# A change to a kernel

A Trainium2 kernel in raw Bass. Each change is traced through the code before it is run; then its result is given, and at the end why.

## The inputs

From the reference program:

~~~python
D_MODEL = 2048
BATCH = 1
SEQ = 256
DEPTH = 2
CHUNK = 64
HEAD_DIM = 64
ROPE_THETA = 10000.0
EPS = 1e-6
NEG_INF = -1e30
A_HEADS = 8
A_BACK = 8
REL_CLIP = 128
A_WIDTH = A_HEADS * HEAD_DIM
B_HEADS = 16
B_KV_HEADS = 2
B_GROUP = B_HEADS // B_KV_HEADS
WINDOW = 128
B_BACK = WINDOW // CHUNK - 1
B_WIDTH = B_HEADS * HEAD_DIM
B_KV_WIDTH = B_KV_HEADS * HEAD_DIM
C_HEADS = 4
C_DIM = HEAD_DIM
C_VDIM = 2 * HEAD_DIM
C_WIDTH = C_HEADS * C_VDIM
Q_BLOCK = 128
MIX_WIDTH = A_WIDTH + B_WIDTH + C_WIDTH
IN_COLS = [A_WIDTH, A_WIDTH, A_WIDTH, B_WIDTH, B_KV_WIDTH, B_KV_WIDTH, C_WIDTH, C_WIDTH, C_WIDTH]
IN_WIDTH = sum(IN_COLS)
D_FF = 4 * D_MODEL
kernel_name = "hybrid_chunk_streaming_encoder"
_drawn_inputs = setup_inputs
def setup_inputs(seed: int = 0) -> dict:
    key = jax.random.key(seed)
    ks = jax.random.split(key, 20)
    f32 = jnp.float32
    def nrm(k, shape, scale):
        return jax.random.normal(k, shape, f32) * scale
    def gain(k, shape):
        return 1.0 + 0.02 * jax.random.normal(k, shape, f32)
    L = DEPTH
    return {
        "x": jax.random.normal(ks[0], (BATCH, SEQ, D_MODEL), f32),
        "norm1_g": gain(ks[1], (L, D_MODEL)),
        "w_in": nrm(ks[2], (L, D_MODEL, IN_WIDTH), D_MODEL ** -0.5),
        "a_qnorm_g": gain(ks[3], (L, HEAD_DIM)),
        "a_knorm_g": gain(ks[4], (L, HEAD_DIM)),
        "a_rel_bias": nrm(ks[5], (L, A_HEADS, 2 * REL_CLIP + 1), 0.1),
        "b_qnorm_g": gain(ks[6], (L, HEAD_DIM)),
        "b_knorm_g": gain(ks[7], (L, HEAD_DIM)),
        "b_sinks": nrm(ks[8], (L, B_HEADS), 0.5),
        "c_qnorm_g": gain(ks[9], (L, C_DIM)),
        "c_knorm_g": gain(ks[10], (L, C_DIM)),
        "c_lambda_q1": nrm(ks[11], (L, C_DIM), 0.1),
        "c_lambda_k1": nrm(ks[12], (L, C_DIM), 0.1),
        "c_lambda_q2": nrm(ks[13], (L, C_DIM), 0.1),
        "c_lambda_k2": nrm(ks[14], (L, C_DIM), 0.1),
        "c_subln_g": gain(ks[15], (L, C_VDIM)),
        "w_out": nrm(ks[16], (L, MIX_WIDTH, D_MODEL), MIX_WIDTH ** -0.5),
        "norm2_g": gain(ks[17], (L, D_MODEL)),
        "w_up": nrm(ks[18], (L, D_MODEL, D_FF), D_MODEL ** -0.5),
        "w_down": nrm(ks[19], (L, D_FF, D_MODEL), D_FF ** -0.5),
    }
def setup_inputs(seed=0):
    import zlib
    import numpy as np
    out = dict(_drawn_inputs(seed))
    spreads = {}
    factors = {'norm1_g': 3.223,
     'a_qnorm_g': 8.0,
     'a_knorm_g': 8.0,
     'a_rel_bias': 6.883,
     'b_qnorm_g': 8.0,
     'b_knorm_g': 8.0,
     'b_sinks': 8.0,
     'c_qnorm_g': 5.85,
     'c_knorm_g': 5.398,
     'c_lambda_q1': 4.092,
     'c_lambda_q2': 3.028,
     'c_lambda_k2': 2.67,
     'c_subln_g': 6.217}
    for name, (base, spread) in spreads.items():
        noise = np.random.default_rng([zlib.crc32(name.encode()), seed]).standard_normal(out[name].shape)
        drawn = base * np.exp(spread * noise) if base else spread * noise
        out[name] = __import__('jax').numpy.asarray(drawn.astype(out[name].dtype))
    for name, factor in factors.items():
        out[name] = (out[name] * factor).astype(out[name].dtype)
    return out
~~~

## The kernel

This version passes the check below. Parts that the changes do not touch are left out, as marked.

~~~python
from contextlib import ExitStack
import concourse.bass as bass
import numpy as np
from concourse import mybir
F32 = mybir.dt.float32
F32R = mybir.dt.float32r
I32 = mybir.dt.int32
ALU = mybir.AluOpType
ACT = mybir.ActivationFunctionType
AX_X = mybir.AxisListType.X
P = 128
D = 2048
SEQ = 256
DEPTH = 2
CHUNK = 64
HD = 64
# ... lines 17 to 19 left out
KT = D // P
IN_W = 4352
D_FF = 4 * D
CW = 512
# ... lines 24 to 26 left out
PROJ = [("Cq", 2816, 512), ("Ck", 3328, 512), ("Cv", 3840, 512), ("Bkv", 2560, 256), ("Bq0", 1536, 512),
        ("Bq1", 2048, 512), ("Aq", 0, 512), ("Ak", 512, 512), ("Av", 1024, 512)]
NPROJ = len(PROJ)
UPC = 8
QK = [0, 1, 3, 4, 5, 6, 7]
ROPED = [0, 1, 3, 4, 5]
PU = NPROJ * UPC
PAIRS_CB, PAIRS_A = [6, 7, 2, 3, 4, 5], [0, 1]
OUT = ([(c, k) for c in (0, 1) for k in PAIRS_CB] + [(c, k) for k in PAIRS_A for c in (0, 1)]
       + [(c, k) for c in (2, 3) for k in PAIRS_CB + PAIRS_A])
OUT_LAST = {c: PU + max(i for i, u in enumerate(OUT) if u[0] == c) for c in range(4)}
UP0 = PU + len(OUT)
LOOP0 = UP0 + 32
LOOPS, LOOP_UNITS = 3, 64
DOWN3 = LOOP0 + LOOPS * LOOP_UNITS
UNITS = DOWN3 + 32
# ... lines 43 to 59 stand in the diff
POOL_SCALES = {61: 6, 69: 7}
JOBS = 32
# ... lines 62 to 74 left out
T_USE = {**{n + 3: ("x1", 5 + n) for n in range(3)}, 14: ("qk", 0, 0), 15: ("qk", 0, 1), 23: ("qk", 1, 0), 24: ("qk", 1, 1),
         39: ("qk", 3, 0), 46: ("qk", 4, 0), 47: ("qk", 4, 1), 53: ("qk", 5, 0), 55: ("qk", 5, 1), 57: ("mixC", 6),
         59: ("qk", 6, 0), 61: ("qk", 6, 1), 65: ("mixC", 7), 67: ("qk", 7, 0), 69: ("qk", 7, 1)}
# ... lines 78 to 87 stand in the diff
T_BEFORE = 6
PANEL_STEPS = [s for s in T_STEPS if T_USE[s][0] != "qk"]
PANEL_NUMBER = {s: n for n, s in enumerate(PANEL_STEPS)}
PANELS = len(PANEL_STEPS)
PANELS_BEFORE = 5
PANEL_OF_MIX = {T_USE[s][1]: n for n, s in enumerate(PANEL_STEPS) if T_USE[s][0] == "mixC"}
# ... lines 94 to 99 left out
STATS_EARLY = (56, 64)
EARLY_PANELS = [s for s in PANEL_STEPS if s < UPC]
# ... lines 102 to 108 stand in the diff
def sliding(j):
    return 8 <= j < 24
# ... lines 111 to 115 left out
BIG = 3.0e38
# ... lines 117 to 123 left out
def encoder(nc, x_in, norm1_g, w_in, a_qnorm_g, a_knorm_g, a_rel_bias, b_qnorm_g, b_knorm_g, b_sinks, c_qnorm_g,
            c_knorm_g, c_lambda_q1, c_lambda_k1, c_lambda_q2, c_lambda_k2, c_subln_g, w_out, norm2_g, w_up, w_down,
            consts, out):
    with ExitStack() as ctx:
        def sb(name, shape, dt=F32):
            return ctx.enter_context(nc.sbuf_tensor(name, shape, dt))
        def sem(name):
            return ctx.enter_context(nc.semaphore(name))
# ... lines 132 to 134 left out
        ht = [sb(f"ht_{h}", [P, KT, SEQ], F32R) for h in ("hi", "lo")]
# ... lines 136 to 141 left out
        with ExitStack() as mlp_only:
            def over(name, shape, dt=F32):
                return mlp_only.enter_context(nc.sbuf_tensor(name, shape, dt))
# ... lines 145 to 148 left out
            totals = over("totals", [P, 4, CW])
# ... lines 150 to 165 left out
        with ExitStack() as mlp_only:
            s_raw = mlp_only.enter_context(nc.sbuf_tensor("s_raw", [P, 2, 4, P], F32))
# ... lines 168 to 181 left out
        psum = ctx.enter_context(nc.psum_tensor("psum", [P, 8, CW], F32))
# ... lines 183 to 198 left out
        evicted = [sem("evicted0"), sem("evicted1")]
# ... lines 200 to 226 left out
        relu2 = sem("relu2")
        h_hi = sem("h_hi")
        h_done = sem("h_done")
# ... lines 230 to 241 left out
        stored = sem("stored")
        row0_done, row0_out = sem("row0_done"), sem("row0_out")
# ... lines 244 to 249 stand in the diff
        diag_ready, scale_ready, scale_copied = sem("diag_ready"), sem("scale_ready"), sem("scale_copied")
        H_CHUNKS = 16
        class Place:
            def __init__(self, l, i=None):
                self.l, self.i = l, i
            def at(self, per_layer, n, per_turn=0):
                v = self.l * per_layer + n
                return v if self.i is None else v + self.i * per_turn
            def unit(self, u):
                return self.at(UNITS, u, LOOP_UNITS)
            def evictions(self, chunk):
                p = chunk % 2
                return self.at(EVICTIONS[p], before(chunk, p) + 1, LOOP_EVICTIONS)
# ... lines 263 to 268 left out
        def has_own_lo(pl, u):
            return pl.unit(u) % UNITS in SUMMED_PAIR
# ... lines 271 to 280 stand in the diff
                elif kind == "up":
                    for q in range(4):
                        for k in range(UPC):
                            yield s, "up", q // 2, q, k, n
# ... lines 285 to 293 stand in the diff
            pl = Place(l)
            for s in range(UP0):
                do_mix(pl, s)
            for st in mlp_steps(UP0, ["up"]):
                do_mlp(pl, *st)
# ... lines 299 to 305 stand in the diff
                return s // UPC, s % UPC, PROJ[s // UPC][2]
            c, k = OUT[s - PU]
            return NPROJ + c, k, CW
        def bcast(ap, shape):
            return ap.to_broadcast(shape)
        def late_chunk(s, part, c, k, lag):
            if part == "up":
                if k == lag and c > 0:
                    return c - 1, (c - 1) + (0 if s < LOOP0 else 4)
                return None
            if c == 0 and k == lag:
                return 3, 3 if s < DOWN3 else 3 + 4 * LOOPS
            return None
        def late_count(pl, s):
# ... lines 320 to 326 stand in the diff
            at = pair_at(pl, u)
            if at is None or at[2] // 2 not in SEVEN:
                return None
            turn, d, m = at
            return m % 2, pl.l * SEVENS + (2 * turn + d) * len(SEVEN) + SEVEN.index(m // 2)
        def sevens_after(pl, d):
            return pl.l * SEVENS + (2 * pl.i + d + 1) * len(SEVEN)
# ... lines 334 to 343 stand in the diff
            step = blocks[1] - blocks[0] if len(blocks) > 1 else 1
            first = len(BLOCKS[0]) if b else 0
            return slice(8 * b + blocks[0], 8 * b + blocks[-1] + 1, step), slice(first, first + len(blocks)), len(blocks)
        def used(pl, s):
            return pl.l < DEPTH - 1 or s < DOWN3
# ... lines 349 to 353 left out
        def _(sp):
            def raw_is_free(pl, u):
                if is_summed(pl, u - RAWS):
                    sp.wait_ge(*lo_sum_of(pl, u - RAWS))
                    if has_own_lo(pl, u - RAWS):
                        sp.wait_ge(hi_ready, pl.unit(u - RAWS + 1))
                else:
                    sp.wait_ge(split_done, vector_splits(pl.unit(u - RAWS + 1)) + RAWS)
            def load(pl, u, w, width, offset, cols):
                raw_is_free(pl, u)
                sp.dma_start(raw_ring[:, u % RAWS, :, 0:cols],
                             bass.AP(w.tensor, offset, [[width, P], [P * width, 2], [1, cols]])).then_inc(raw_loaded[u % RAWS], 16)
# ... lines 366 to 368 left out
            def mix(pl, s):
                u = s + FIRST_LOADS
                if pl.l == 0 and s == 12:
                    sp.dma_start(const[:, CONST_MASK:ON_CHIP], bass.AP(consts.tensor, C_MASK, [[CONSTS, P], [CHUNK, 8], [1, 1]]), allow_slow_non_contiguous=True).then_inc(const_loaded, 16)
# ... lines 373 to 381 left out
                if s == 34:
                    sp.wait_ge(evicted[3 % 2], pl.evictions(3) + 1)
                    sp.dma_start(v_mid[0:CHUNK, :], v_b[CHUNK:P, 0, :]).then_inc(mid_loaded, 16)
                    sp.dma_start(v_mid[CHUNK:P, :], v_b[0:CHUNK, 1, :]).then_inc(mid_loaded, 16)
                if s == 36:
                    sp.wait_ge(ext_stored, 16)
                    at = pl.l * (8 * EXT) + 1 + CHUNK
                    sp.wait_ge(maxed, pl.at(JOBS, 1))
                    sp.dma_start(bias_t[0:CHUNK, :, CHUNK:SEQ],
                                 bass.AP(ext_dram.tensor, at, [[1, CHUNK], [EXT, 8], [1, SEQ - CHUNK]])).then_inc(bias_loaded, 16)
                    sp.dma_start(bias_t[CHUNK:P, :, :],
                                 bass.AP(ext_dram.tensor, at, [[1, CHUNK], [EXT, 8], [1, SEQ]])).then_inc(bias_loaded, 16)
            def load_up(pl, u, c, k):
                i = 0 if pl.i is None else pl.i
# ... lines 396 to 403 stand in the diff
                sp.dma_start(raw_ring[:, u % RAWS, :, :].rearrange("p j n -> p (j n)"),
                             bass.AP(w_down.tensor, pl.l * (D_FF * D) + row * D + d * 2 * CW, [[D, P], [1, 2 * CW]])).then_inc(raw_loaded[u % RAWS], 16)
            def mlp(pl, s, part, buf, c, k, n):
# ... lines 407 to 424 stand in the diff
            sp.dma_start(rows[R_G1:R_G1 + DEPTH * KT, :], norm1_g.rearrange("l (k p) -> (l k) p", p=P)).then_inc(g1_loaded, 16)
            for u in range(FIRST_LOADS):
                load_x(sp, u)
                load_proj(Place(0), u, 0)
            for l in range(DEPTH):
                layer_steps(sp, l, mix, mlp)
            for c in range(4):
                n = CHUNKS - 4 + c
                if c == 3:
                    sp.wait_ge(row0_out, 1)
                    sp.dma_start(out[0, 0:P, c * CW:(c + 1) * CW], x[:, 0, c * CW:(c + 1) * CW]).then_inc(stored, 16)
# ... lines 436 to 442 stand in the diff
        @block.tensor
        def _(pe):
# ... lines 445 to 449 left out
            def rows_unit(pl, u, src, kts, chunk, first, last, cols):
                slot, p, bank = u % AHEAD, chunk % 2, banks(chunk)
                if first and chunk:
                    pe.wait_ge(evicted[p], pl.evictions(chunk))
                if first and not chunk:
                    pe.wait_ge(maxed, pl.at(JOBS, 1))
                    pe.wait_ge(pt_copied, pl.at(FILLS, 1))
                pe.wait_ge(hi_ready, pl.unit(u + 1))
                final = pl.l == DEPTH - 1 and u == UNITS - 1
                tiles = [(j, kt, r) for j, kt in enumerate(kts) for r in range(RT)]
                for group in [[t for t in tiles if t[2] == r] for r in range(RT)] if final else [tiles]:
                    for j, kt, r in group:
                        for n, t in enumerate(src):
                            pe.matmul(bank[r][:, 0:cols], t[:, kt, r * P:(r + 1) * P], w_hi[:, slot, j, 0:cols],
                                      start=first and j == 0 and n == 0, stop=False, skip_group_check=True)
                    unit_is_split(pl, u)
                    for j, kt, r in group:
                        mm = pe.matmul(bank[r][:, 0:cols], src[0][:, kt, r * P:(r + 1) * P], w_lo[:, slot, j, 0:cols],
                                       start=False, stop=last and j == 1, skip_group_check=True)
                    if final and r == 0:
                        mm.then_inc(row0_done, 1)
                mm.then_inc(unit_done, 1)
            def up_unit(pl, u, k, chunk):
                slot, p, bank = u % AHEAD, chunk % 2, up_banks(chunk)
# ... lines 474 to 486 stand in the diff
                    mm = pe.matmul(bank[:, f, 0:SEQ], w_lo[:, w, j, f * P:(f + 1) * P], xt[0][:, kt, :], start=False,
                                   stop=kt == KT - 1, skip_group_check=True)
                mm.then_inc(unit_done, 1)
            def three(bank, a, w, first, hold=None):
                (a_hi, a_lo), (b_hi, b_lo) = a, w
                pe.matmul(bank, a_hi, b_hi, start=first, stop=False, skip_group_check=True)
# ... lines 493 to 503 left out
            def pair_steps(pl, s, d, m):
                kp, half = m // 2, m % 2
                a, b = k_blocks(kp)
                if d == 0 and m in (0, KPS):
                    pe.wait_ge(h_done, pl.at(H_CHUNKS, 2 + 2 * (m // KPS), 4))
                if d == 0 and m == 0:
                    pe.wait_ge(evicted[1], pl.evictions(17))
                if kp in SEVEN:
                    if not half:
                        seven_products(pl, s, d, kp, a, b)
                else:
                    pe.wait_ge(hi_ready, pl.unit(s + 1))
# ... lines 516 to 522 stand in the diff
                    for r, h in QUARTERS:
                        mm = pe.matmul(quarter(r, h), h_tile(kt, r)[0], lo_of(pl, s)[:, h, :], start=False, stop=True, skip_group_check=True)
                    mm.then_inc(unit_done, 1)
            def seven_products(pl, s, d, kp, a, b):
# ... lines 527 to 533 stand in the diff
                def s_tile(n):
# ... lines 535 to 541 stand in the diff
                def quarters():
                    pe.wait_ge(hi_ready, pl.unit(s + 2))
                    mm = three(quarter(0, 0), h_tile(b, 0), w_tile(s + 1, 0), False, lambda: unit_is_split(pl, s + 1))
                    if last:
                        mm.then_inc(pair_done, 1)
                    mm = three(quarter(0, 1), s_tile(3), w_tile(s + 1, 1), False)
                    if last:
                        mm.then_inc(pair_done, 1)
# ... lines 550 to 559 left out
                if last:
                    bank, of, t, _ = products.pop(0)
                    mm = three(bank, of, [t_hi[:, t, :], t_lo[:, t, :]], False, lambda: pe.wait_ge(t_lo_ready, number + 1))
                    mm.then_inc(pair_done, 1)
# ... lines 564 to 569 left out
                mm.then_inc(sevens_done, 1)
# ... lines 571 to 579 left out
            def use_t(pl, s):
                use = T_USE[s]
                if use[0] == "qk":
                    c = use[1]
                    pe.wait_ge(normed, pl.at(len(NORMS), NORMS.index(use[1:]) + 1))
                    if c == 3:
                        blocks = [head_sq[:, r * SEQ + g * P:r * SEQ + (g + 1) * P] for g in range(2) for r in range(RT)]
                    else:
                        blocks = [head_in[:, use[2] * CW + b * P:use[2] * CW + (b + 1) * P] for b in range(4)]
                elif use[0] == "mixC":
                    k = use[1]
                    pe.wait_ge(mix_ready, pl.l + 1)
                    blocks = [mixed[:, r, b * P:(b + 1) * P] for b in (2 * (k - 6), 2 * (k - 6) + 1) for r in range(RT)]
# ... lines 593 to 599 stand in the diff
                    blocks = x_panel(use[1])
                pe.wait_ge(t_free, pl.at(T_USES, T_BEFORE + T_NUMBER[s]))
                pe.wait_ge(pv_copied, pl.at(MIXES, 1 + sum(v <= s for v in VALUES)))
                transposes(blocks)
            def scores(pl, n):
# ... lines 605 to 614 left out
                if sliding(2 * n):
                    for r in range(RT):
                        for m, h in enumerate(halves):
                            for t in range(2):
                                c = 2 * r + t
                                first = max(c - 1, 0) * CHUNK
# ... lines 621 to 698 left out
            def mlp(pl, s, part, buf, c, k, n):
                if part == "up":
# ... lines 701 to 710 left out
                    if s == UP0 + 5:
                        pe.wait_ge(diag_ready, pl.l + 1)
                        for r in range(RT):
                            mm = pe.matmul(psum[:, 0, r * P:(r + 1) * P], s_raw[:, 1, 0, :], s_raw[:, 0, r, :], start=True, stop=True)
                        mm.then_inc(scale_ready, 1)
# ... lines 716 to 724 stand in the diff
            pe.wait_ge(zeroed, 1)
            for _ in range(3):
# ... lines 727 to 730 left out
            pe.transpose(psum[:, 6, 0:n_g1], rows[0:n_g1, :], const[0:n_g1, 0:n_g1]).then_inc(t_ready, 1)
# ... lines 732 to 742 left out
        def _(act):
            def split_hi(pl, u, cols=CW):
                act.wait_ge(raw_loaded[u % RAWS], pl.at(16 * UNITS // RAWS, 16 * (u // RAWS + 1), 16 * LOOP_UNITS // RAWS))
# ... lines 746 to 750 left out
                if seven is not None and seven[0] == 1:
                    act.wait_ge(t_raw_ready, seven[1] + 1)
                    if seven[1]:
                        act.wait_ge(sevens_done, seven[1])
# ... lines 755 to 757 left out
            def negate_ahead(pl, u):
                act.wait_ge(raw_loaded[u % RAWS], pl.at(16 * UNITS // RAWS, 16 * (u // RAWS + 1), 16 * LOOP_UNITS // RAWS))
# ... lines 760 to 764 left out
            def hi_of_panel(pl, s, n=None):
                if n is None:
                    n, use, wait = pl.at(PANELS, PANELS_BEFORE + PANEL_NUMBER[s]), T_USE[s], None
# ... lines 768 to 775 left out
            def square_x(pl, which, c, count, waits):
                for s, v in waits:
                    act.wait_ge(s, v)
                for r in range(RT):
                    if count is not None or r:
                        act.wait_ge(x_squared, r if count is None else count + r)
                    act.activation(junk, x[:, r, c * CW:(c + 1) * CW], ACT.Square,
                                   accum_out=x_sums[:, which, r, c:c + 1]).then_inc(x_squared, 1)
            def evict_proj(pl, c):
# ... lines 785 to 789 left out
                for r in range(RT):
# ... lines 791 to 800 left out
                    last = act.activation(dst, src, ACT.Copy, scale=scale)
# ... lines 802 to 815 left out
            def exponentials(pl, j):
# ... lines 817 to 821 left out
                last = act.activation(s[:, rest], s[:, rest], ACT.Exp, bias=neg_max[:, j, 1:2], scale=-1.0,
                                      accum_out=sums[:, j, 1:2])
                if 8 <= j < 24:
                    h = j - 8
                    last = act.activation(sink_e[:, h, :], neg_max[:, j, :], ACT.Exp, bias=cur[:, SINK + h:SINK + h + 1])
# ... lines 827 to 872 left out
            def activations(pl, s, part, c, k, n):
# ... lines 874 to 877 left out
                if late is not None:
                    q, count = late
                    act.wait_ge(relu2, pl.at(H_CHUNKS, count + 1, 4))
                    act.copy(ht[0][:, 4 * q:4 * q + 4, :].rearrange("p k n -> p (k n)"), mlp_t[q % 2][:, :]).then_inc(h_hi, 1)
# ... lines 882 to 887 left out
            def mlp(pl, s, part, buf, c, k, n):
# ... lines 889 to 894 left out
                activations(pl, s, part, c, k, n)
                if s in EXPS_X2:
                    cc = EXPS_X2[s]
                    square_x(pl, 1, cc, pl.at(16, 8 + 2 * cc), [(evicted[(NPROJ + cc) % 2], pl.evictions(NPROJ + cc) + 1)])
# ... lines 899 to 905 stand in the diff
                act.wait_ge(lam_dot, 1)
# ... lines 907 to 909 left out
            start = Place(0)
# ... lines 911 to 917 left out
        def _(dve):
            links = [0]
            def link(ins):
                links[0] += 1
                ins.then_inc(dve_chain, 1)
                dve.wait_ge(dve_chain, links[0])
# ... lines 924 to 945 left out
            def first_sums(pl, u):
                for v in (u, u + 1):
                    dve.wait_ge(raw_loaded[v % RAWS], pl.at(16 * UNITS // RAWS, 16 * (v // RAWS + 1), 16 * LOOP_UNITS // RAWS))
# ... lines 949 to 964 left out
            def token_lo(b, count):
                _, where, nb = s_places(b)
                dve.wait_ge(s_hi_ready, count + 1)
                dve.tensor_tensor(s_lo[:, where, :, :], s_raw[:, 0:nb, :, :], s_hi[:, where, :, :].bitcast(F32), ALU.subtract).then_inc(s_done, 1)
            def quarter_x(r, h, d):
                return x[:, r, (2 * d + h) * CW:(2 * d + h + 1) * CW]
            def take_quarters(pl, s, d, which):
                for n in which:
# ... lines 973 to 979 stand in the diff
            def take_totals(pl, turn):
                dve.wait_ge(sevens_done, pl.l * SEVENS + (2 * turn + 1) * len(SEVEN))
                if turn == 0:
                    dve.tensor_copy(totals[:, :, :], psum[:, 0:4, :]).then_inc(totals_out, 1)
                else:
                    dve.tensor_tensor(totals[:, :, :], psum[:, 0:4, :], totals[:, :, :], ALU.add).then_inc(totals_out, 1)
            def add_sums(q, d, n):
                q1, q5, q6, q7 = (q[:, g, :] for g in range(4))
                x11, x12, x21, x22 = (quarter_x(r, h, d) for r in range(2) for h in range(2))
                to, of = [(x11, q1), (q6, q1), (x12, q5), (x22, q5), (x12, q6), (q7, q6), (x21, q7), (x22, q7)][n]
# ... lines 990 to 1003 stand in the diff
                to, of = [(own, q1.unsqueeze(1).unsqueeze(1).to_broadcast([P, 2, 2, CW])), (own[:, :, 1, :], q5.unsqueeze(1).to_broadcast([P, 2, CW])),
                          (own[:, 1, :, :], q6.unsqueeze(1).to_broadcast([P, 2, CW])), (own[:, 1, :, :], q7.unsqueeze(1).to_broadcast([P, 2, CW])),
                          (own[:, 0, 1, :], q6)][n]
                last = dve.tensor_tensor(to, to, of, ALU.add)
                if n < 4:
                    link(last)
                else:
                    last.then_inc(pair_out, 1)
            def row_scales(pl):
                dve.wait_ge(rstd_ready, pl.at(2, 2))
                dve.memset(s_raw[:, 1, 0, :], 1.0)
                for r in range(RT):
                    last = dve.tensor_scalar(s_raw[:, 0, r, :], ident, rstd[:, 1, r:r + 1], None, ALU.mult)
                last.then_inc(diag_ready, 1)
            def panel_v(pl, s, n=None):
                if n is None:
                    use, slot, bank = T_USE[s], PANEL_NUMBER[s] % 2, ps_t[:, :]
# ... lines 1021 to 1023 left out
                    kind, k, g = use[0], use[1], par[:, 0, :] if pl.l == 0 and s in EARLY_PANELS else cur
# ... lines 1025 to 1039 left out
            def panel_lo(pl, s, n=None):
                if n is None:
                    use, slot = T_USE[s], PANEL_NUMBER[s] % 2
# ... lines 1043 to 1081 left out
            def head_norm(pl, c, r):
# ... lines 1083 to 1085 left out
                if c == 3:
                    for r in range(RT):
# ... lines 1088 to 1090 left out
                        last = dve.tensor_tensor(dst, src, f, ALU.mult)
# ... lines 1092 to 1096 left out
            def mask_and_max(pl, j):
# ... lines 1098 to 1100 left out
                for r, (lo, n) in enumerate(((0, P), (P, width(j) - P))):
                    if j < 24:
                        col = CONST_MASK + (0 if sliding(j) and r else (SEQ - n) // CHUNK)
                        add = const[:, col:col + n // CHUNK].unsqueeze(2).to_broadcast([P, n // CHUNK, CHUNK])
                    else:
                        add = bass.AP(bias_t[:, :, :].tensor, (j - 24) * SEQ + n - 1, [[8 * SEQ, P], [-CHUNK, n // CHUNK], [-1, CHUNK]])
                    to, of = (v.rearrange("p (c d) -> p c d", d=CHUNK) for v in (probs[:, j % 4, lo:lo + n], ps_s[j % 2][:, lo:lo + n]))
                    first = BIG if not 8 <= j < 24 else cur[:, NSINK + j - 8:NSINK + j - 7]
                    last = dve.tensor_tensor_reduce(to, of, add, -0.125, first,
                                                    ALU.add, ALU.min, neg_max[:, j, r:r + 1])
                last.then_inc(maxed, 1)
            def combine(pl, h):
# ... lines 1113 to 1121 left out
                for r, (lo, hi) in enumerate(parts):
                    last = dve.scalar_tensor_tensor(a[:, lo:hi], a[:, lo:hi], small[:, 6, r:r + 1], b[:, lo:hi], ALU.mult, ALU.add)
# ... lines 1124 to 1128 left out
            def post_c(pl, part):
                if part == 0:
                    dve.wait_ge(pv_copied, pl.at(MIXES, 5))
                    for r in range(RT):
                        for h in range(4):
                            v = mixed[:, r, h * P:(h + 1) * P]
                            last = dve.tensor_tensor_reduce(
# ... lines 1136 to 1142 left out
            def weight(pl, n):
# ... lines 1144 to 1150 left out
                for m in range(2):
                    p = probs[:, (j + m) % 4, :]
                    for r, (lo, hi) in enumerate(((0, P), (P, width(j)))):
                        last = dve.tensor_scalar(p[:, lo:hi], p[:, lo:hi], f[:, 2 * m + r:2 * m + r + 1], None, ALU.mult)
# ... lines 1155 to 1232 left out
            def mlp(pl, s, part, buf, c, k, n):
# ... lines 1234 to 1243 left out
                if s == UP0 + 3:
                    row_scales(pl)
                if s == UP0 + 6:
                    dve.wait_ge(scale_ready, pl.l + 1)
                    dve.tensor_copy(row_scale[:, :], psum[:, 0, 0:SEQ]).then_inc(scale_copied, 1)
# ... lines 1249 to 1257 stand in the diff
                        dve.wait_ge(unit_done, pl.unit(s + 1 + AHEAD))
                    dve.wait_ge(evicted[p], pl.evictions(n))
                    for r in range(RT):
# ... lines 1261 to 1263 left out
                        if final and r == 1:
                            last.then_inc(row0_out, 1)
                            dve.wait_ge(unit_done, pl.unit(s + 1 + AHEAD))
                        last = dve.tensor_tensor(v, acc[:, 2 * p + r, :], v, ALU.add)
                    last.then_inc(evicted[p], 1)
                if s == UNITS - 1 and more:
                    split_lo(pl, s + AHEAD)
                if part == "up" and k == UPC - 1:
                    v = mlp_t[c % 2][:, :].rearrange("p (f q) -> p f q", f=4)
                    dve.wait_ge(lo_out, pl.at(H_CHUNKS, (c + 1) + (0 if s < LOOP0 else 4), 4))
                    dve.tensor_tensor(v, up_banks(n)[:, :, 0:SEQ], v, ALU.add).then_inc(evicted[n % 2], 1)
                late = late_chunk(s, part, c, k, 0)
                if late is not None:
                    q, count = late
                    m = 16 if part == "pair" else n - 1
                    dve.wait_ge(evicted[m % 2], pl.evictions(m) + 1)
                    link(dve.scalar_tensor_tensor(mlp_t[q % 2][:, :], mlp_t[q % 2][:, :], 0.0, mlp_t[q % 2][:, :], ALU.max, ALU.mult))
                    v = mlp_t[q % 2][:, :].rearrange("p (f q) -> p f q", f=4)
                    dve.tensor_tensor(v, v, row_scale[:, :].unsqueeze(1).to_broadcast([P, 4, SEQ]), ALU.mult).then_inc(relu2, 1)
                made = sums_made(pl, s, part, c, k, 1)
                if made is not None:
                    dve.wait_ge(relu2, late_count(pl, s))
# ... lines 1286 to 1290 left out
                if late is not None:
                    q, count = late
                    dve.wait_ge(h_hi, pl.at(H_CHUNKS, count + 1, 4))
# ... lines 1294 to 1298 left out
            def tables():
# ... lines 1300 to 1303 left out
                for l in range(DEPTH):
                    for m in range(2):
                        a, b = (lam_in[:, n * P + l * HD:n * P + (l + 1) * HD] for n in (2 * m, 2 * m + 1))
                        last = dve.tensor_tensor_reduce(mixed[:, 1, (2 * l + m) * HD:(2 * l + m + 1) * HD], a, b, 1.0, 0.0,
# ... lines 1308 to 1346 left out
        def _(pool):
            links = [0]
            def link(ins):
                links[0] += 1
                ins.then_inc(pool_chain, 1)
                pool.wait_ge(pool_chain, links[0])
# ... lines 1353 to 1367 left out
            def rope_tables(l):
                half = HD // 2
                cos, sin = (const[:, k:k + RT * half].rearrange("p (r d) -> p r d", r=RT) for k in (CONST_COS, CONST_SIN))
                for t in range(4):
                    for lo in (0, half):
# ... lines 1373 to 1375 left out
                        last = pool.tensor_tensor(rope_s[:, t, :, lo:lo + half], sin, other, ALU.mult)
# ... lines 1377 to 1382 left out
            def head_scale(l, c):
                n = 4 if c == 3 else 16
                pool.wait_ge(summed, Place(l).at(len(QK), QK.index(c) + 1))
                rsqrt(small[:, 8, 0:n], small[:, 5, 0:n], n, 1.0 / HD).then_inc(head_rstd, 1)
            def chunk(l, c):
# ... lines 1388 to 1397 left out
                for r in range(1 if c < 2 else RT):
# ... lines 1399 to 1404 left out
                    pool.tensor_tensor(a_r[:, :, hi], a_r[:, :, hi], b_r[:, :, hi], ALU.add).then_inc(roped, 1)
# ... lines 1406 to 1408 left out
            pool.wait_ge(cos_loaded, 16)
# ... lines 1410 to 1416 stand in the diff
                rsqrt(rstd[:, 0, :], small[:, 4, 0:RT], RT, 1.0 / D).then_inc(rstd_ready, 1)
# ... lines 1418 to 1425 left out
                for n, u in enumerate(SUMMED_UNITS):
# ... lines 1427 to 1429 left out
                    pool.dma_start(lo_of(pl, u), raw_ring[:, u % RAWS, :, :],
                                   accum_op=ALU.add).then_inc(lo_sum_of(pl, u)[0], 16)
# ... lines 1432 to 1434 left out
def _constants():
    c = np.zeros((P, CONSTS), np.float32)
    c[:, C_ID:C_ID + P] = np.eye(P, dtype=np.float32)
    row = np.arange(P)[:, None] // CHUNK + 2
# ... lines 1439 to 1461 left out
~~~

## The check

Each version is built for the chip and then run in the instruction-level simulator with its race detector on. The run must end, and the outputs must be finite and agree with the reference within bounds. A version can fail by a data race, a semaphore race, a deadlock, NaN or inf, wrong values, a read of memory that it has not written, or a refusal by the build. The simulator fills memory that was never written with NaN and refuses most reads of bytes that still belong to an earlier tile. The race detector takes semaphore waits and drains, with what follows from them, as order. Queue order serves between TensorE's matmuls and transposes, except in the row-tile case below; on another engine it does not order a compute instruction's write after an earlier compute instruction's read, whatever the distance. It also counts as data races, when nothing orders them, two engines on one PSUM bank and 32-partition quadrant, reads included; two matmuls from different row tiles of one tiling mode into one bank and quadrant; and two Pool instructions in which different Q7 cores both read or both write the same 16 partitions, the cores being counted from each operand's start partition. A wait on an engine's compute instruction covers its earlier compute instructions. Most reads of SBUF or PSUM bytes last written under another tensor's name are refused, padding included.

## Change 1, to the kernel above

~~~diff
--- before.py
+++ after.py
@@ -43,17 +43,21 @@
 AHEAD = 4
 RAWS = 8
 FIRST_LOADS = 4
-CHUNKS = NPROJ + 4 + 4 + 4 * LOOPS + 8
+CHUNKS = NPROJ + 4 + 4 + 4 * LOOPS + 2
 EVICTIONS = [(CHUNKS - 1) // 2, CHUNKS // 2]
 LOOP_EVICTIONS = 2
 PAIR_UNITS = 32
 KPS = 8
 SEVEN = (1, 3, 5, 7)
 BLOCKS = {b: [kp % 4 for kp in SEVEN if kp // 4 == b] for b in range(2)}
-SEVENS = LOOPS * 2 * len(SEVEN)
+SEVENS = (LOOPS * 2 + 1) * len(SEVEN)
 TURN_OUTS = 9
+LAYER_OUTS = LOOPS * TURN_OUTS + 4
+TAIL = DOWN3 + 2 * KPS
+TURNS = LOOPS + 1
 SUMMED_UNITS = list(range(55, 83, 2))
 SUMMED_PAIR = [LOOP0 + LOOP_UNITS * i + 16 * d + m for i in range(LOOPS) for d in range(2) for m in (0, 8)]
+SUMMED_PAIR += [DOWN3, DOWN3 + 8]
 SUMMED_UNITS += SUMMED_PAIR
 NEGATED_AHEAD = 6
 VECTOR_SPLITS = UNITS - len(SUMMED_UNITS)
@@ -78,10 +82,9 @@
 for _c in range(4):
     for _n in range(2):
         T_USE[OUT_LAST[_c] + 2 + 2 * _n + (3 if _c == 1 else 0)] = ("x2", 2 * _c + _n)
-for _c in range(2):
-    for _n in range(2):
-        T_USE[DOWN3 + 16 + 4 * _c + 3 + 2 + 2 * _n] = ("x1", 2 * _c + _n)
-T_USE[DOWN3 + 16 + 8 + 3 + 2] = ("x1", 4)
+for _n in range(4):
+    T_USE[DOWN3 + 21 + 2 * _n] = ("x1", _n)
+T_USE[DOWN3 + 29] = ("x1", 4)
 T_STEPS = sorted(T_USE)
 T_NUMBER = {s: n for n, s in enumerate(T_STEPS)}
 T_USES = len(T_STEPS)
@@ -102,7 +105,7 @@
 FIRST_HI = {**{s: [s + 3] for s in range(6)}, 6: [9, 10], 7: [11]}
 FIRST_SPLITS = {**{s: [s + 2] for s in range(6)}, 6: [8, 9], 7: [10, 11]}
 EXPS_X1, EXPS_X2 = 0, {OUT_LAST[c] + 1: c for c in range(4)}
-EXPS_X1_LATE = {DOWN3 + 16 + 4 * c + 4: c for c in range(3)}
+EXPS_X1_LATE = {DOWN3 + 22 + 2 * c: c for c in range(3)}
 G1, G1_NEXT, G2, A_GAIN, SUBLN, NLAM, SINK, NSINK, ONE, PARS = 0, 16, 32, 48, 49, 50, 51, 67, 83, 84
 R_G1, R_G2, R_AQ, R_AK, R_SUB, ROWS = 0, 32, 64, 66, 68, 70
 C_ID, C_MASK, C_MASKB, C_COS, C_SIN, CONSTS = 0, 128, 384, 640, 704, 768
@@ -244,6 +247,7 @@
         pair_done, pair_out = sem("pair_done"), sem("pair_out")
         sevens_done = sem("sevens_done")
         totals_out = sem("totals_out")
+        x_summed = sem("x_summed")
         t1_ready, t_raw_ready, t_hi_ready, t_lo_ready = (sem(f"{n}_ready") for n in ("t1", "t_raw", "t_hi", "t_lo"))
         t2_ready = sem("t2_ready")
         s_raw_ready, s_hi_ready, s_done = sem("s_raw_ready"), sem("s_hi_ready"), sem("s_done")
@@ -271,10 +275,10 @@
         def lo_of(pl, u):
             return lo_own[:, :, :] if has_own_lo(pl, u) else w_lo[:, u % AHEAD, :, :]
         def mlp_steps(first, kinds):
-            s, n = first, {UP0: 13, LOOP0: 17, DOWN3: 17 + 4 * LOOPS}[first]
+            s, n = first, {UP0: 13, LOOP0: 17, TAIL: 17 + 4 * LOOPS}[first]
             for kind in kinds:
-                if kind == "pair":
-                    for d in range(2):
+                if kind in ("pair", "first"):
+                    for d in range(2 if kind == "pair" else 1):
                         for m in range(2 * KPS):
                             yield s, "pair", None, d, m, None
                             s += 1
@@ -285,9 +289,9 @@
                             s += 1
                         n += 1
                 else:
-                    for c in range(8):
-                        for k in range(4):
-                            yield s, "down", c // 4, c, k, n
+                    for c in (2, 3):
+                        for k in range(UPC):
+                            yield s, "down", None, c, k, n
                             s += 1
                         n += 1
         def layer_steps(eng, l, do_mix, do_mlp):
@@ -299,7 +303,9 @@
             for i in range(LOOPS):
                 for st in mlp_steps(LOOP0, ["pair", "up"]):
                     do_mlp(Place(l, i), *st)
-            for st in mlp_steps(DOWN3, ["down"]):
+            for st in mlp_steps(LOOP0, ["first"]):
+                do_mlp(Place(l, LOOPS), *st)
+            for st in mlp_steps(TAIL, ["down"]):
                 do_mlp(pl, *st)
         def proj_or_out(s):
             if s < PU:
@@ -320,7 +326,7 @@
             return pl.l * H_CHUNKS + (2 if s < LOOP0 else 4 * (pl.i + 1) + (0 if s < LOOP0 + PAIR_UNITS else 2))
         def pair_at(pl, u):
             w = u - LOOP0 + LOOP_UNITS * (pl.i or 0)
-            if 0 <= w < LOOPS * LOOP_UNITS and w % LOOP_UNITS < PAIR_UNITS:
+            if 0 <= w < TAIL - LOOP0 and w % LOOP_UNITS < PAIR_UNITS:
                 return w // LOOP_UNITS, w % PAIR_UNITS // (2 * KPS), w % (2 * KPS)
             return None
         def seven_at(pl, u):
@@ -334,10 +340,10 @@
         def k_blocks(kp):
             return 8 * (kp // 4) + kp % 4, 8 * (kp // 4) + kp % 4 + 4
         def sums_made(pl, s, part, c, k, lag):
-            if part == "up" and c == 2 and k == lag and (s < LOOP0 or pl.i < LOOPS - 1):
-                return 0, pl.l * 2 * LOOPS + 2 * (0 if s < LOOP0 else pl.i + 1)
+            if part == "up" and c == 2 and k == lag:
+                return 0, pl.l * 2 * TURNS + 2 * (0 if s < LOOP0 else pl.i + 1)
             if part == "pair" and c == 0 and k == lag:
-                return 1, pl.l * 2 * LOOPS + 2 * pl.i + 1
+                return 1, pl.l * 2 * TURNS + 2 * pl.i + 1
             return None
         def s_places(b):
             blocks = BLOCKS[b]
@@ -396,8 +402,8 @@
                 col = (c + (0 if u < LOOP0 else 4)) * CW + i * (4 * CW)
                 load(pl, u, w_up, D_FF, pl.l * (D * D_FF) + k * 2 * P * D_FF + col, CW)
             def load_down(pl, u, c, k):
-                row = (c // 4 + 2 * LOOPS) * (D_FF // 8) + k * 2 * P
-                load(pl, u, w_down, D, pl.l * (D_FF * D) + (row * D + (c % 4) * CW), CW)
+                row = LOOPS * D + k * 2 * P
+                load(pl, u, w_down, D, pl.l * (D_FF * D) + row * D + c * CW, CW)
             def load_pair(pl, u, turn, d, m):
                 raw_is_free(pl, u)
                 row = turn * D + k_blocks(m // 2)[m % 2] * P
@@ -407,18 +413,17 @@
                 u = s + FIRST_LOADS
                 if pair_at(pl, u) is not None:
                     load_pair(pl, u, *pair_at(pl, u))
+                elif part == "pair" and pl.i == LOOPS:
+                    load_down(pl, u, 2, u - LOOP0 - 2 * KPS)
                 elif part == "pair":
                     load_up(pl, u, 0, u - LOOP0 - PAIR_UNITS)
                 elif part == "up":
                     n = c * UPC + k + FIRST_LOADS
+                    load_up(pl, u, n // UPC, n % UPC)
+                else:
+                    n = c * UPC + k + FIRST_LOADS
                     if n < 4 * UPC:
-                        load_up(pl, u, n // UPC, n % UPC)
-                    else:
-                        load_down(pl, u, 0, n - 4 * UPC)
-                else:
-                    n = c * 4 + k + FIRST_LOADS
-                    if n < 32:
-                        load_down(pl, u, n // 4, n % 4)
+                        load_down(pl, u, n // UPC, n % UPC)
                     elif pl.l < DEPTH - 1:
                         load_proj(pl, u, pl.l + 1)
             assert DEPTH == 2
@@ -436,7 +441,10 @@
                     sp.wait_ge(evicted[n % 2], Place(DEPTH - 1).evictions(n) + 1)
                     sp.dma_start(out[0, P:SEQ, c * CW:(c + 1) * CW], x[:, 1, c * CW:(c + 1) * CW]).then_inc(stored, 16)
                     break
-                sp.wait_ge(evicted[n % 2], Place(DEPTH - 1).evictions(n) + 1)
+                if c < 2:
+                    sp.wait_ge(x_summed, DEPTH)
+                else:
+                    sp.wait_ge(evicted[n % 2], Place(DEPTH - 1).evictions(n) + 1)
                 sp.dma_start(out[0, :, c * CW:(c + 1) * CW].rearrange("(r p) n -> p r n", p=P),
                              x[:, :, c * CW:(c + 1) * CW]).then_inc(stored, 16)
             sp.wait_ge(stored, 16 * 5)
@@ -474,13 +482,13 @@
                 if k == 0:
                     pe.wait_ge(evicted[p], pl.evictions(chunk))
                 if k == 0 and pl.i is not None and chunk == 18:
-                    pe.wait_ge(pair_out, pl.at(LOOPS * TURN_OUTS, 9, TURN_OUTS))
+                    pe.wait_ge(pair_out, pl.at(LAYER_OUTS, 9, TURN_OUTS))
                 pe.wait_ge(hi_ready, pl.unit(u + 1))
                 tiles = [(2 * k + j, f, slot, j) for j in range(2) for f in range(4)]
                 for kt, f, w, j in tiles:
                     both = xt_both[:, kt, :, :].rearrange("p h q -> p (h q)")
                     if kt == 0 and pl.i is not None and chunk == 17:
-                        pe.wait_ge(pair_out, pl.at(LOOPS * TURN_OUTS, 5 + f, TURN_OUTS))
+                        pe.wait_ge(pair_out, pl.at(LAYER_OUTS, 5 + f, TURN_OUTS))
                     pe.matmul(bank[:, f, :], w_hi[:, w, j, f * P:(f + 1) * P], both, start=kt == 0, stop=False, skip_group_check=True)
                 unit_is_split(pl, u)
                 for kt, f, w, j in tiles:
@@ -516,7 +524,7 @@
                     kt = b if half else a
                     for n, (r, h) in enumerate(QUARTERS):
                         if d == 1 and m == 0:
-                            pe.wait_ge(pair_out, pl.at(LOOPS * TURN_OUTS, 1 + n, TURN_OUTS))
+                            pe.wait_ge(pair_out, pl.at(LAYER_OUTS, 1 + n, TURN_OUTS))
                         for j, t in enumerate(h_tile(kt, r)):
                             pe.matmul(quarter(r, h), t, w_hi[:, s % AHEAD, h, :], start=m == 0 and j == 0, stop=False, skip_group_check=True)
                     unit_is_split(pl, s)
@@ -527,7 +535,7 @@
                 i, first, last = SEVEN.index(kp), kp == SEVEN[0], kp == KPS - 1
                 _, number = seven_at(pl, s)
                 if d == 0:
-                    pe.wait_ge(s_done, pl.l * 2 * LOOPS + 2 * pl.i + kp // 4 + 1)
+                    pe.wait_ge(s_done, pl.l * 2 * TURNS + 2 * pl.i + kp // 4 + 1)
                 if first and d == 0:
                     pe.wait_ge(evicted[0], pl.evictions(18))
                 swap = last or first and d == 1
@@ -535,7 +543,7 @@
                     return [t[:, i, n, :] for t in (s_hi, s_lo)]
                 def own():
                     if first and d == 1:
-                        pe.wait_ge(totals_out, pl.l * LOOPS + pl.i + 1)
+                        pe.wait_ge(totals_out, pl.l * TURNS + pl.i + 1)
                     pe.wait_ge(hi_ready, pl.unit(s + 1))
                     three(psum[:, 0, :], h_tile(a, 0), w_tile(s, 0), first, lambda: unit_is_split(pl, s))
                     three(psum[:, 1, :], s_tile(0), w_tile(s, 1), first).then_inc(unit_done, 2 if swap else 1)
@@ -593,7 +601,9 @@
                 else:
                     c = use[1] // 2
                     n = NPROJ + c if use[0] == "x2" else CHUNKS - 4 + c
-                    if use[0] == "x1" and c >= 2 and s < PU:
+                    if use[0] == "x1" and c < 2:
+                        pe.wait_ge(x_summed, pl.l + 1)
+                    elif use[0] == "x1" and c >= 2 and s < PU:
                         pe.wait_ge(evicted[n % 2], pl.at(EVICTIONS[n % 2], 1))
                     else:
                         pe.wait_ge(evicted[n % 2], Place(pl.l).evictions(n) + 1)
@@ -716,9 +726,11 @@
                 elif part == "pair":
                     pair_steps(pl, s, c, k)
                 else:
-                    if k == 0 and c % 4 == 0:
-                        pe.wait_ge(h_done, pl.at(H_CHUNKS, 4 * LOOPS + 2 * (buf + 1)))
-                    rows_unit(pl, s, ht, (8 * buf + 2 * k, 8 * buf + 2 * k + 1), n, k == 0, k == 3, CW)
+                    if k == 0 and c == 2:
+                        pe.wait_ge(pair_out, pl.l * LAYER_OUTS + LOOPS * TURN_OUTS + 2)
+                    if k == 0 and c == 3:
+                        pe.wait_ge(totals_out, (pl.l + 1) * TURNS)
+                    rows_unit(pl, s, ht, (2 * k, 2 * k + 1), n, k == 0, k == UPC - 1, CW)
                 if s in T_USE and used(pl, s):
                     use_t(pl, s)
             pe.sem_inc(unit_done, AHEAD)
@@ -899,7 +911,7 @@
                 if s in EXPS_X1_LATE and used(pl, s):
                     cc = EXPS_X1_LATE[s]
                     m = CHUNKS - 4 + cc
-                    square_x(pl, 0, cc, pl.at(16, 16 + 2 * cc), [(evicted[m % 2], pl.evictions(m) + 1)])
+                    square_x(pl, 0, cc, pl.at(16, 16 + 2 * cc), [(x_summed, pl.l + 1) if cc < 2 else (evicted[m % 2], pl.evictions(m) + 1)])
             def tables():
                 act.wait_ge(ext_ready, 1)
                 act.dma_start(ext_dram.rearrange("l h n -> (l h) n"), rel_rows[:, 0:EXT]).then_inc(ext_stored, 16)
@@ -973,7 +985,7 @@
                     if n == 0:
                         dve.wait_ge(unit_done, pl.unit(s + 1 + AHEAD))
                     else:
-                        dve.wait_ge(pair_done, pl.at(LOOPS * 6, 3 * d + n, 6))
+                        dve.wait_ge(pair_done, pl.at(LOOPS * 6 + 3, 3 * d + n, 6))
                     r, h = [(1, 1), (0, 0), (0, 1), (1, 0)][n]
                     v = quarter_x(r, h, d)
                     dve.tensor_tensor(v, psum[:, 4 + n, :], v, ALU.add).then_inc(pair_out, 1)
@@ -990,14 +1002,13 @@
                 return dve.tensor_tensor(to, to, of, ALU.add)
             def add_totals(pl, n):
                 if n == 0:
-                    dve.wait_ge(pair_out, (pl.l + 1) * LOOPS * TURN_OUTS)
-                    dve.wait_ge(totals_out, (pl.l + 1) * LOOPS)
-                if n in (0, 4):
-                    dve.wait_ge(evicted[(17 + 4 * LOOPS + n // 4) % 2], pl.evictions(17 + 4 * LOOPS + n // 4) + 1)
-                link(add_sums(totals, 0, n))
+                    dve.wait_ge(pair_out, (pl.l + 1) * LAYER_OUTS)
+                    dve.wait_ge(totals_out, (pl.l + 1) * TURNS)
+                last = add_sums(totals, 0, n)
+                link(last) if n < 7 else last.then_inc(x_summed, 1)
             def add_second(pl, n):
                 if n == 0:
-                    dve.wait_ge(pair_out, pl.at(LOOPS * TURN_OUTS, 8, TURN_OUTS))
+                    dve.wait_ge(pair_out, pl.at(LAYER_OUTS, 8, TURN_OUTS))
                     dve.wait_ge(sevens_done, sevens_after(pl, 1))
                 own = x[:, :, 2 * CW:4 * CW].rearrange("p r (h n) -> p r h n", h=2)
                 q1, q5, q6, q7 = (psum[:, g, :] for g in range(4))
@@ -1249,9 +1260,13 @@
                     dve.wait_ge(scale_copied, pl.l + 1)
                 if part == "up" and pl.i is not None and c == 0 and k < 5:
                     add_second(pl, k)
-                if DOWN3 + 4 <= s < DOWN3 + 12:
-                    add_totals(pl, s - DOWN3 - 4)
-                if part == "down" and k == 3:
+                if s == TAIL:
+                    dve.wait_ge(sevens_done, (pl.l + 1) * SEVENS)
+                    dve.tensor_tensor(totals[:, :, :], psum[:, 0:4, :], totals[:, :, :], ALU.add).then_inc(totals_out, 1)
+                if TAIL < s < TAIL + 5:
+                    for n_sum in range(2):
+                        add_totals(pl, 2 * (s - TAIL - 1) + n_sum)
+                if part == "down" and k == UPC - 1:
                     p = n % 2
                     final = pl.l == DEPTH - 1 and s == UNITS - 1
                     if not final:
@@ -1410,7 +1425,7 @@
             pool.wait_ge(gains_loaded, 16 * 4)
             for l in range(DEPTH):
                 if l:
-                    pool.wait_ge(relu2, l * H_CHUNKS)
+                    pool.wait_ge(s_done, l * 2 * TURNS)
                 rope_tables(l)
                 pl = Place(l)
                 pool.wait_ge(row_total, pl.l + 1)
~~~

### Trace

1. The hunks, in order:
   - Constants: `CHUNKS` 37 to 31, `SEVENS` 24 to 28, new `LAYER_OUTS` 31, `TAIL` = DOWN3+16, `TURNS` 4. `SUMMED_PAIR` gains DOWN3 and DOWN3+8.
   - `T_USE` and `EXPS_X1_LATE`: steps of the tail panels and squares.
   - New semaphore `x_summed`.
   - `mlp_steps`/`layer_steps`: a fourth half turn ("first"), then down chunks c = 2, 3.
   - `pair_at`, `sums_made`, `load_down`, SP's `mlp`: bounds and weight addresses.
   - Output stores of columns 0 and 1 wait on `x_summed`.
   - PE: `pair_out`, `s_done`, `totals_out` strides, panel waits, down waits.
   - ACT: squares of x wait on `x_summed`.
   - DVE: `pair_done` stride, `add_totals`, a last addition into `totals`.
   - Pool: `rope_tables` of layer 1 waits on `s_done` in place of `relu2`.

2. Unit count. "first" yields 16 steps, s = LOOP0..LOOP0+15, under `Place(l, 3)`. `pl.unit(LOOP0)` adds 3*64 = 192, which gives DOWN3. The tail yields 2*8 = 16 steps from DOWN3+16 to DOWN3+31 = UNITS-1. 192 is a multiple of 4 and 8, so `u % AHEAD` and `u % RAWS` keep their slots.

3. Chunks. The tail starts at n = 17+12 = 29, then 30; `CHUNKS - 4 + c` gives 29 for c=2 and 30 for c=3. The old numbers were 35 and 36, with the same parities. `EVICTIONS` goes from [18,18] to [15,15], three fewer of each parity, and six chunks (three odd, three even) are gone. `before` is left out; the removed chunks are at the end, so the count stays consistent.

4. Loads. In the last up phase (i=2), s=LOOP0+60 gives u=LOOP0+64, w=64+128=192 < 208, so turn 3, d 0, m 0: row 6144, columns 0..1023. Last pair load is w=207. With i=3 and s=LOOP0+12, u=LOOP0+16, w=208 is None; `load_down(pl, u, 2, 0)` reads row 3*2048, column 1024. Through s=LOOP0+15, k=3. At TAIL, n=2*8+0+4=20 gives c=2, k=4. At c=3, k=3, n=31, the last; at k=4, n=32, `load_proj` with u=UNITS. No unit is missed or loaded twice.

5. Arithmetic. Turn 3 covers h rows 6144..8191 for columns 0..1023 by the pair scheme. Down c=2,3 covers `(2*k, 2*k+1)` for k=0..7, the same 2048 rows for columns 1024..2047. `stop` is at k=7. The four column blocks each get the last fourth once.

6. Is h complete for these readers? `late_chunk` in the half turn returns (3, 3) since s < DOWN3, and `pl.at(16, 4, 4)` with i=3 is 16l+16. `m = 16` gives evictions(16)+6+1, chunk 28. PE waits for `h_done` 14 at m=0 and 16 at m=8. The tail drops its own wait but follows m=8 on PE, so that closes.

7. Token sums. Up with i=2, c=2 returns (0, 8l+6); pair with i=3 returns (1, 8l+7). `late_count` gives 16l+14 and 16l+16. PE waits `s_done` 8l+7 and 8l+8. Eight per layer are made and eight waited for.

8. Seven-products. `seven_at` gives 28l+24..27 for turn 3, d=0, and the DVE wait at TAIL is 28(l+1). `sevens_done` in earlier turns uses the same stride. `totals_out` per layer: three calls of `take_totals` plus the new addition make 4, if the call is tied to d=1. The call's line is left out; nothing printed shows a second addition in turn 3.

9. Are the quarters of turn 3 taken? For n=0 `take_quarters` waits for unit_done of s+1+AHEAD, that is step s's own unit. PE's first d=1 unit waits for `pair_out`; a take of d=0 placed on that step would lock the passing code. So it belongs to the end of d=0, which the half turn has. `pair_out` per layer is 3*9+4 = 31. `pair_done` is 21l+18+n, matching the three increments of the last seven pair.

10. PSUM banks of the tail. Which banks does chunk 29 use? Sevens occupy 0..3 and wait `evicted[0]`; quarters occupy 4..7 and wait `evicted[1]`. Formerly chunk 29 began without waiting for even chunk 28, so its banks lie outside 0..3. It is read as `acc[:, 2*p + r]`; transposes use bank 1. That points to banks 4 and 5. Up chunk 17 waits out 5+f for its f-th bank, so bank 4 is emptied first, then 5: `+ 2` is enough. Chunk 30 (even) waits `totals_out` (l+1)*4, which covers DVE's read of banks 0..3. `banks` is left out, but no printed line contradicts this.

11. Transposes in bank 1 at DOWN3+21: is bank 1 emptied? PE waits `x_summed` l+1, and `add_totals` began with `pair_out` 31(l+1) and `totals_out` 4(l+1). Closed.

12. DVE tail. At TAIL the read of `totals` follows turn 2's write through `totals_out`, PE, `sevens_done`. `add_totals` waits `totals_out`. Steps TAIL+1..TAIL+4 run n = 0,1 to 6,7; links order 0..6, and n=7 increments `x_summed`. No link follows n=7; the wait on it covers the earlier ones. Columns 1024.. are touched by evictions at TAIL+7 and TAIL+15, after the `pair_out` wait.

13. Deadlock? PE at DOWN3+21 waits for DVE step DOWN3+20. DVE there needs sevens and quarters through DOWN3+15, plus `hi_ready` of unit DOWN3+24, which needs PE's units through DOWN3+20. ACT square steps are DOWN3+22, 24, 26; cc=2 needs chunk 29, whose last unit is DOWN3+23. `T_USE` steps stay 21, 23, 25, 27, 29. No cycle appears.

14. Overlaid memory. `totals` now lives until DOWN3+20. ACT and PE pass `x_summed` before the next layer's attention writes. Pool's tables may take the place of `s_raw`: `s_done` 8 follows DVE's last read of it and, by `s_hi_ready`, ACT's. It also follows `relu2` 16, through the DVE wait in step 7. If the tables lay over `s_hi` or `t_hi`, still read in turn 3, a race would arise; the layout lines are left out, and `s_raw` has its own stack just before later allocations.

15. Summed units. DOWN3 and DOWN3+8 enter `SUMMED_UNITS` in ascending order; `VECTOR_SPLITS` follows from its length, 28 now. `has_own_lo` sees `pl.unit(u) % UNITS` with i=3. Pool's loop picks both up. `lo_sum_of` is left out; the count stays even.

16. Output. Columns 0 and 1 wait `x_summed` 2; columns 2 and 3 wait chunks 29 and 30, with the row-0 half on `row0_out`. Five stores, 80, as waited for.

17. Forecast: no printed line gives a certain fault. Remaining risks are bank placement and the overlay in left-out lines. The riskiest new access is PE's chunk 29 write over quarter banks, closed by `pair_out ... LOOPS * TURN_OUTS + 2`. The version is expected to pass.

Verdict before the run: it passes the check (chance of passing: 82 in 100).

### Result

The version passed the check. It also gave the right result on a Trainium2 chip.

## Why change 1 passed

A near version read memory that it had not written, or went out of bounds:

~~~text
RuntimeError: Attempt to read data for sbuf tensor s_raw (id: 37) accessed memory that's potentially conflicting with
  - rope_c (line 132, 
~~~

From that version to this one:

~~~diff
--- before.py
+++ after.py
@@ -1426,5 +1426,5 @@
             for l in range(DEPTH):
                 if l:
-                    pool.wait_ge(relu2, l * H_CHUNKS)
+                    pool.wait_ge(s_done, l * 2 * TURNS)
                 rope_tables(l)
                 pl = Place(l)
~~~

The easiest place to break was Pool's `rope_tables(l)` for layer 1. The message shows that `rope_c` shares bytes with `s_raw`.

Before the change, the last sums of a layer came from the `pair` case at `pl.i` = 2. DVE made them before `relu2` could reach 16, so `relu2` at `l * H_CHUNKS` protected them.

The added half turn runs under `Place(l, LOOPS)`, and `sums_made` now yields a set there as well. At its first step DVE increments `relu2` to 16. Only then does it pass `dve.wait_ge(relu2, late_count(pl, s))`, also 16, fill `s_raw`, and read it in `token_lo`. With the old wait, Pool could write the tables while that set was still pending. The near version stopped on a read of `s_raw` that conflicts with `rope_c`. Which engine's read it was the message does not say; `token_lo` is likely.

`pool.wait_ge(s_done, l * 2 * TURNS)` waits for 8. `token_lo` increments `s_done` twice per turn over four turns, so 8 is the last subtraction that reads `s_raw`. It comes after `s_hi_ready`, which likely covers the high part's read.

The deciding rule comes from the code and the message: bytes may pass to another tensor only after the earlier tensor's last reader.

The trace in hindsight. The forecast was right. Step 14 decided it: `s_done` 8 follows DVE's last read of `s_raw`, while step 7 gives the counts, `relu2` 16 before the last set and `s_done` 8 after it. The trace did not say that the old `relu2` wait would now fail, though its numbers show it. Step 8 rested on the left-out call of `take_totals`, step 9 on the left-out placement of `take_quarters`, step 10 on the unprinted `banks`, step 14 on the memory layout, step 15 on `lo_sum_of`. The near message settles that `rope_c` overlaps `s_raw`; the pass and the right chip result found no fault in the bank placement or in the overlay over `s_hi` or `t_hi`.

To carry over. When a loop gains a further partial turn, find every wait that marked the end of use of an overlaid buffer and check that its semaphore still comes after the new last read, not merely after the step that starts the new work.
